# A change to a kernel

A Trainium2 kernel in raw Bass. Each change is traced through the code before it is run; then its result is given, and at the end why.

## The inputs

From the reference program:

~~~python
D_MODEL = 1024
BATCH = 1
SEQ = 256
DEPTH = 2
N_MIXERS = 2
N_MLSTM_LAYERS = (DEPTH + N_MIXERS - 1) // N_MIXERS
N_ATTN_LAYERS = DEPTH // N_MIXERS
MLSTM_HEADS = 4
MLSTM_QK_DIM = D_MODEL // (2 * MLSTM_HEADS)
MLSTM_V_DIM = D_MODEL // MLSTM_HEADS
MLSTM_CHUNK = 128
MLSTM_N_GATES = 4 * MLSTM_HEADS
MLSTM_IN_WIDTH = 2 * MLSTM_HEADS * MLSTM_QK_DIM + 2 * D_MODEL + MLSTM_N_GATES
FGATE_BIAS_LO = 3.0
FGATE_BIAS_HI = 6.0
ATTN_HEAD_DIM = 64
ATTN_Q_HEADS = D_MODEL // ATTN_HEAD_DIM
ATTN_KV_HEADS = 4
ATTN_GROUP = ATTN_Q_HEADS // ATTN_KV_HEADS
WINDOW = 128
ATTN_BLOCK = 128
ATTN_IN_WIDTH = (ATTN_Q_HEADS + 2 * ATTN_KV_HEADS) * ATTN_HEAD_DIM
ROPE_THETA = 10000.0
D_FF = -(-(8 * D_MODEL) // (3 * 256)) * 256
EPS = 1e-6
DEPTH_2 = 1
N_META = 16
BLOCK_Q = 128
RMS_EPS = 1e-6
MLA_HEADS = 16
MLA_Q_RANK = 256
MLA_KV_RANK = 128
MLA_NOPE_DIM = 64
MLA_ROPE_DIM = 32
MLA_V_DIM = 64
MLA_WIDTH = MLA_HEADS * MLA_V_DIM
FOX_HEADS = 16
FOX_HEAD_DIM = 64
def setup_inputs(seed=0):
    out = dict(first_inputs(seed))
    for name, value in second_inputs(seed + 1).items():
        if name != "x":
            out[name + "_2"] = value
    return out
def setup_inputs(seed=0):
    import zlib
    import numpy as np
    out = dict(_drawn_inputs(seed))
    spreads = {}
    factors = {'mlstm_norm_w': 3.129, 'attn_sink': 40.634, 'norm_ffn_w': 3.12}
    for name, (base, spread) in spreads.items():
        noise = np.random.default_rng([zlib.crc32(name.encode()), seed]).standard_normal(out[name].shape)
        drawn = base * np.exp(spread * noise) if base else spread * noise
        out[name] = __import__('jax').numpy.asarray(drawn.astype(out[name].dtype))
    for name, factor in factors.items():
        out[name] = (out[name] * factor).astype(out[name].dtype)
    return out
~~~

## The kernel

This version passes the check below. Parts that the changes do not touch are left out, as marked.

~~~python
from contextlib import ExitStack
import numpy as np
import concourse.bass as bass
from concourse import mybir
from concourse.alu_op_type import AluOpType as ALU
F32 = mybir.dt.float32
F32R = mybir.dt.float32r
I32 = mybir.dt.int32
ACT = mybir.ActivationFunctionType
AX = mybir.AxisListType.X
P = 128
R = 2
S = P * R
M = 16
L = M + S
D = 1024
KT = D // P
CH = 512
# ... lines 19 to 22 left out
HD = 64
NH = 16
FB = 11
TWO_PI = 2.0 * np.pi
# ... lines 27 to 33 stand in the diff
PC = {}
_at = 0
for _name, _n in (("norm_mix0", 8), ("norm_mix1", 8), ("norm_ffn0", 8), ("norm_ffn1", 8), ("mlstm_norm", 8),
                  ("pre_norm", 8), ("q_norm", 2), ("kv_norm", 1), ("b_gate", 4), ("fox_b", 1), ("inv_freq", 1),
                  ("sign", 1), ("sink", 16)):
# ... lines 39 to 41 left out
L0_CONST = 2 * P + H0 * P
# ... lines 43 to 48 stand in the diff
    keys += [(n, c, r) for n in ("mv", "mo", "mout") for c in range(2) for r in range(R)]
# ... lines 50 to 53 left out
    keys += [("ffn1", f, r) for f in range(FB) for r in range(R)]
# ... lines 55 to 79 stand in the diff
        ("fk", 3): C_FK, ("fk", 7): C_FK + 1, ("fq", 3): C_FQ, ("fq", 7): C_FQ + 1}
for _name, _c in (("mv", C_MV), ("mo", C_MO), ("mout", C_MOUT), ("aout", C_AOUT), ("zm", C_ZM), ("brm", C_BRM),
                  ("ga", C_GA), ("zf", C_ZF), ("brf", C_BRF), ("gb", C_GB), ("out", C_OUT)):
    for _j in range(2):
# ... lines 84 to 91 stand in the diff
    ST[_name] = _at
# ... lines 93 to 99 stand in the diff
            return ctx.enter_context(nc.sbuf_tensor(name, shape, dt))
        def sem(name):
# ... lines 102 to 107 stand in the diff
        s_raw = sb("s_raw", [P, 2, D])
# ... lines 109 to 115 left out
        ident = sb("ident", [P, P])
# ... lines 117 to 122 left out
        def ar(off, *shape):
            n = int(np.prod(shape))
            v = arena[:, off:off + n]
            names = "abcd"[:len(shape)]
            if len(shape) == 1:
                return v
            return v.rearrange(f"p ({' '.join(names)}) -> p {' '.join(names)}", **dict(zip(names[1:], shape[1:])))
        def pcol(name, k=0, n=1):
            return par[:, PC[name] + k:PC[name] + k + n]
        y_hi = s_hi[:, :, :].rearrange("p a b -> p (a b)").rearrange("p (k t) -> p k t", k=KT)
        y_lo = s_lo[:, :, :].rearrange("p a b -> p (a b)").rearrange("p (k t) -> p k t", k=KT)
# ... lines 134 to 137 left out
        XN = ar(4224, R, D)
# ... lines 139 to 154 left out
        aqT, akT, a_v, a_mask = ar(0, 8, S), ar(2048, 2, S), ar(2560, R, S), ar(3072, R, S)
        cosT, sinT, a_o = ar(3584, S), ar(3840, S), ar(6272, R, D)
        a_sw, a_tmp, ang = ar(8320, 2, S), ar(8832, 2, S), ar(9344, 3, S)
        pos_i = ar(11648, S).bitcast(I32)
        a_sm, a_pt = ar(10112, 2, R, S), ar(11136, 4, P)
        fkT, fqT, f_v, f_vm = ar(0, 8, L), ar(2176, 8, S), s_raw[:, :, :], ar(6272, D)
        kT, v_m, v_mm = ar(7296, NH, L), ar(11648, R, D), ar(13696, D)
        o_fox, y_mix = ar(7296, R, D), ar(9344, R, D)
        q_h, sm, pt = ar(14720, 2, S), ar(15232, 2, 416), ar(16064, 640)
        b2c, b2k = ar(16704, L + S), ar(15232, L + P)
        c_mask, q_tab, k_tab, k_sum = b2c[:, 0:L], b2c[:, L:], b2k[:, 0:L], b2k[:, L:]
        cn, cqn = ar(0, 3, KC0), ar(1392, 3, 384)
# ... lines 167 to 173 stand in the diff
        w_hi_ok, w_lo_ok = sem("w_hi_ok"), sem("w_lo_ok")
        s_landed = [sem("s_landed0"), sem("s_landed1")]
        s_hi_ok, s_lo_ok, s_used = sem("s_hi_ok"), sem("s_lo_ok"), sem("s_used")
        acc_ready = [sem("acc_ready0"), sem("acc_ready1")]
        acc_free = [sem("acc_free0"), sem("acc_free1")]
        tp_ready, st_hi_ok, st_lo_ok = sem("tp_ready"), sem("st_hi_ok"), sem("st_lo_ok")
# ... lines 180 to 188 left out
        def landed(i):
            return 16 * (i + 1)
        block = ctx.enter_context(nc.Block())
        gr_ok, fa_ok, fe_ok, rows_ok, mc_ps, mc_ok = (sem(n) for n in ("gr_ok", "fa_ok", "fe_ok", "rows_ok", "mc_ps", "mc_ok"))
        kn_ps, kn_ok, bc_ps, t_ok, in_ps, ei_ok = (sem(n) for n in ("kn_ps", "kn_ok", "bc_ps", "t_ok", "in_ps", "ei_ok"))
        s0_ps, wt_ok, sd_ok, kw_ok, c_ps, c_ok, qi_ok = (sem(n) for n in ("s0_ps", "wt_ok", "sd_ok", "kw_ok", "c_ps", "c_ok", "qi_ok"))
        n_ps, rd_ok, hf_ok, n_done, hs_ok, va_ok = (sem(n) for n in ("n_ps", "rd_ok", "hf_ok", "n_done", "hs_ok", "va_ok"))
        ang_ok, tab_ok, sw_ok, rot_ok = (sem(n) for n in ("ang_ok", "tab_ok", "sw_ok", "rot_ok"))
# ... lines 197 to 206 stand in the diff
            def main_half(c, g):
                dst = w_raw[:, g, :, :].rearrange("p k n -> p (k n)")
                sp.dma_start(dst, w_main[c, g]).then_inc(w_landed[g], 16)
# ... lines 210 to 251 left out
        def _(pool):
# ... lines 253 to 259 left out
            pool.dma_start(a_mask, c_l1.rearrange("p (r s) -> p r s", r=R)).then_inc(c1_landed, 16)
            pool.dma_start(pos_i[:, :], pos_d.to_broadcast([P, S])).then_inc(pos_landed, 16)
            pool.wait_ge(h_ready, 3)
            pool.dma_start(b2c, c_b2[:, 0:L + S]).then_inc(c2_landed, 16)
# ... lines 264 to 284 stand in the diff
        def _(pe):
# ... lines 286 to 318 left out
# ... lines 319 to 331 stand in the diff
                        ins = pe.transpose(b[:, M + r * P:M + (r + 1) * P], src(r, k), ident[:, :])
                    ins.then_inc(tp_ready, 1)
            def st_wait(name, k=None):
                pe.wait_ge(st_lo_ok, ST[name] + (ST_TILES[name] if k is None else k + 1))
# ... lines 336 to 436 left out
                def turn(f):
                    for r in range(R):
                        pe.wait_ge(acc_free[(n0 + r) % 2], (n0 + r) // 2 + f + 1)
                    for ks in range(2):
                        for r in range(R):
                            ins = pe.transpose(bank[2][:, ks * S + r * P:ks * S + (r + 1) * P],
                                               ffn_nat[:, 1, r, ks * P:(ks + 1) * P], ident[:, :])
                    ins.then_inc(g_tp, 1)
# ... lines 445 to 477 left out
            def a_scores(n):
# ... lines 479 to 494 stand in the diff
                                           a_sm[:, n % 2, r, kt * P:(kt + 1) * P], ident[:, :])
# ... lines 496 to 517 stand in the diff
# ... lines 518 to 551 left out
            def mla_query(n):
                b = acc_wait(("uq", n))
                u = U_Q + n // 4
                pe.wait_ge(s_lo_ok, u + 1)
                for ks in range(2):
                    a = ks * CH + (n % 4) * P
# ... lines 558 to 572 stand in the diff
                pe.transpose(bank[5][:, 2 * P:3 * P], s_[:, 2 * M + 2 * P:416], ident[:, :])
                pe.transpose(bank[6][0:M, 0:P], s_[:, 0:M], ident[:, :])
                pe.transpose(bank[6][0:M, P:2 * P], s_[:, M + P:2 * M + P], ident[:, :]).then_inc(pt_ps, 1)
            def values(n, v, vm):
                pe.wait_ge(pt_ok, n + 1)
                pe.wait_ge(ptm_ok, n - A2 + 1)
                pe.wait_ge(o_ok, n)
                pe.matmul(bank[7][:, 0:HD], pt[0:M, 384:384 + P], vm, start=True, stop=False)
                pe.matmul(bank[7][:, 0:HD], pt[:, 0:P], v(0), start=False, stop=True)
                pe.matmul(bank[7][:, HD:2 * HD], pt[0:M, 384 + P:640], vm, start=True, stop=False)
                pe.matmul(bank[7][:, HD:2 * HD], pt[:, P:2 * P], v(0), start=False, stop=False)
                pe.matmul(bank[7][:, HD:2 * HD], pt[:, 2 * P:3 * P], v(1), start=False, stop=True).then_inc(o_ps, 1)
            def rider(key, half):
                kind = key[0]
                if kind in ("fk", "fq"):
                    b = key[1]
                    c = (C_FK if kind == "fk" else C_FQ) + b // 4
                    part_b(c, key, b % 4, 0 if kind == "fk" else M)
                    return
                c = {"fv": C_FV, "zm": C_ZM, "brm": C_BRM, "ga": C_GA, "zf": C_ZF, "brf": C_BRF, "gb": C_GB,
                     "out": C_OUT}[kind] + key[1]
                t = (2, 0, 1)[key[2]] if kind == "fv" else key[2]
                y = kind in ("brm", "brf", "out")
                part_a(c, key, t, 4 * half, 4 * half + 4, sh=y_hi if y else x_hi, sl=y_lo if y else x_lo,
                       moved=M if y else 0)
            def riders(keys, half):
                if len(keys) == 2:
# ... lines 600 to 638 stand in the diff
# ... lines 639 to 643 left out
        def _(act):
            def split_main(c, slot):
                for g in range(2):
                    act.wait_ge(w_landed[g], 16 * c + 16)
                    act.activation(w_hi[:, slot, 4 * g:4 * g + 4, :], w_raw[:, g, :, :], ACT.Copy).then_inc(w_hi_ok, 1)
            def split_side(u, after=None):
                act.wait_ge(s_landed[u % 2], 16 * (u // 2 + 1))
                if after is not None:
                    act.wait_ge(acc_ready[USE[after] % 2], USE[after] // 2 + 1)
                act.activation(s_hi[:, u % 2, :], s_raw[:, u % 2, :], ACT.Copy).then_inc(s_hi_ok, 1)
            def acc_in(key):
                n = USE[key]
                act.wait_ge(acc_ready[n % 2], n // 2 + 1)
                return acc[n % 2]
            def freed(ins, key):
                ins.then_inc(acc_free[USE[key] % 2], 1)
                if key in LAST and LAST[key] + 2 < N_CHUNKS:
                    split_main(LAST[key] + 2, LAST[key] % 2)
# ... lines 662 to 673 stand in the diff
                act.drain()
                act.activation(stat[:, 16:16 + n], stat[:, 16:16 + n], ACT.Exp, scale=-0.5).then_inc(root_ok, 1)
            def sums(name, src, after, value, meta=None):
                act.wait_ge(after, value)
# ... lines 678 to 756 left out
                def gate(f):
                    for r in range(R):
                        act.wait_ge(acc_ready[(n0 + r) % 2], (n0 + r) // 2 + f + 1)
                        act.activation(ffn_nat[:, 0, r, :], acc[(n0 + r) % 2][:, 0:256], ACT.Silu).then_inc(silu_ok, 1)
# ... lines 761 to 804 left out
            def exps(n, tiles, s0, sink=None):
                act.wait_ge(nm_ok, n + 1)
                for r in range(R):
                    ins = act.activation(tiles(r), tiles(r), ACT.Exp, bias=small[:, s0 + 2 + r:s0 + 3 + r],
                                         accum_out=small[:, s0 + 4 + r:s0 + 5 + r])
# ... lines 810 to 817 stand in the diff
# ... lines 818 to 847 left out
            for i, t in enumerate((2, 0, 1)):
                for cc in range(2):
                    if t == 2:
                        carry(v_mm[0:M, cc * CH:(cc + 1) * CH], ("uv", i, cc), rows=M)
                    else:
# ... lines 853 to 872 stand in the diff
                        act.wait_ge(s_lo_ok, N_UNITS)
                    cols = slice(key[1] * CH, (key[1] + 1) * CH)
                    if key[2] == 0:
# ... lines 876 to 885 stand in the diff
                    gate_in(key)
            def meta_turned(n):
# ... lines 888 to 917 stand in the diff
# ... lines 918 to 920 left out
        def _(dve):
# ... lines 922 to 929 left out
            def after_key(key):
                if key in LAST and LAST[key] + 2 < N_CHUNKS:
                    rest_main(LAST[key] + 2, LAST[key] % 2)
            def acc_in(key):
# ... lines 934 to 944 stand in the diff
                        ins = dve.scalar_tensor_tensor(out=lo(k), in0=src, scalar=scale(k), in1=hi(k),
                                                       op0=ALU.mult, op1=ALU.subtract)
                    ins.then_inc(st_lo_ok, 1)
# ... lines 948 to 1170 left out
            def rotated(i, key, out):
# ... lines 1172 to 1176 left out
                dve.tensor_tensor(out, a_tmp[:, i % 2, :], a_sw[:, i % 2, :], ALU.add).then_inc(rot_ok, 1)
                after_key(key)
            for b in range(2):
                rotated(b, ("ak", b), akT[:, b, :])
# ... lines 1181 to 1187 stand in the diff
                for r in range(R):
# ... lines 1189 to 1192 left out
                if sink is None:
# ... lines 1194 to 1200 stand in the diff
                    dve.tensor_tensor(den, den, small[:, s0 + 6:s0 + 8], ALU.add)
                    dve.drain()
# ... lines 1203 to 1223 stand in the diff
            scaled_rows(h).then_inc(xn_ready, 1)
# ... lines 1225 to 1243 left out
            fr = [f_row[0:NH, i, :] for i in range(4)]
# ... lines 1245 to 1251 left out
            dve.wait_ge(f2_ok, 1)
            dve.drain()
            dve.scalar_tensor_tensor(out=fr[1], in0=fr[0], scalar=0.0, in1=fr[2], op0=ALU.min, op1=ALU.subtract)
# ... lines 1255 to 1261 stand in the diff
                    b = acc_in(("uk", p))
                    dve.tensor_copy(kT[0:64, 2 * p, :], b[0:64, 0:L])
                    dve.tensor_copy(kT[0:64, 2 * p + 1, :], b[64:P, 0:L]).then_inc(acc_free[USE[("uk", p)] % 2], 1)
            rest_side(U_Q)
# ... lines 1266 to 1336 stand in the diff
# ... lines 1337 to 1342 left out
def main_chunks(i):
    def cols(w, idx=None):
# ... lines 1345 to 1366 left out
# ... lines 1367 to 1373 stand in the diff
HEADS = [8 * g + j + 4 * e for g in range(2) for j in range(4) for e in range(2)]
def side_units(i):
    g = i["mlstm_w_in"][0][:, 3072:]
    gates = np.zeros((D, P), g.dtype)
# ... lines 1378 to 1429 left out
def kernel(**inputs):
# ... lines 1431 to 1434 left out
    rows = np.stack([np.broadcast_to(i["norm_final_w"], (P, D)), np.broadcast_to(i["post_norm_g_2"][0], (P, D))])
# ... lines 1436 to 1440 left out
# ... lines 1441 to 1448 stand in the diff
~~~

## The check

Each version is built for the chip and then run in the instruction-level simulator with its race detector on. The run must end, and the outputs must be finite and agree with the reference within bounds. A version can fail by a data race, a semaphore race, a deadlock, NaN or inf, wrong values, a read of memory that it has not written, or a refusal by the build. The simulator fills memory that was never written with NaN and refuses most reads of bytes that still belong to an earlier tile.

## Change 1, to the kernel above

~~~diff
--- before.py
+++ after.py
@@ -27,7 +27,7 @@
 C_MQ, C_MK, C_MV, C_MO, C_MOUT = 0, 1, 2, 4, 6
 C_FFN = (8, 24)
 C_AKV, C_AQ, C_AOUT = 19, 20, 22
-C_C0, C_FK, C_FQ, C_FV, C_ZM, C_BRM, C_GA, C_ZF, C_BRF, C_GB, C_OUT = 35, 36, 38, 40, 42, 44, 46, 48, 50, 52, 54
+C_C0, C_FK, C_FQ, C_FV, C_ZM, C_GA, C_BRM, C_ZF, C_GB, C_BRF, C_OUT = 35, 36, 38, 40, 42, 44, 46, 48, 50, 52, 54
 N_CHUNKS = 56
 U_GATES, U_DOWN, U_K, U_V, U_Q = 0, (1, 23), 45, 46, 47
 N_UNITS = 51
@@ -43,6 +43,15 @@
 L1_CONST = R * S
 B2_CONST = L + S + L + P
 KC0 = 464
+def token_major(name, cs=(0, 1), ts=(0, 1)):
+    return [[(name, c, t)] for c in cs for t in ts]
+RIDERS = [[("fk", 2 * n), ("fk", 2 * n + 1)] for n in range(4)]
+RIDERS += [[("fq", 2 * n), ("fq", 2 * n + 1)] for n in range(4)]
+RIDERS += token_major("fv", ts=(0, 1, 2)) + token_major("zm")
+RIDERS += token_major("ga") + token_major("brm") + token_major("zf", (0,)) + token_major("gb", (0,))
+RIDERS += [[] for _ in range(2 * NH - len(RIDERS))]
+MLA_TURNS = {18: (0, 1), 19: (2, 3), 20: (4, 5), 21: (6, 7)}
+TAIL_KEYS = [("zf", 1, r) for r in range(R)] + [("gb", 1, r) for r in range(R)] + [("brf", c, r) for c in range(2) for r in range(R)]
 def acc_plan():
     keys = [("gates",)]
     keys += [("mq", b) for b in range(4)] + [("mk", b) for b in range(4)]
@@ -55,25 +64,14 @@
     keys += [("c0", t) for t in range(3)]
     keys += [("uk", p) for p in range(8)] + [("uv", t, c) for t in range(3) for c in range(2)]
     keys += [("uq", 0)]
-    for n in range(NH):
-        if n + 1 < NH:
-            keys.append(("uq", n + 1))
-        keys += MLA_RIDERS[n]
-    for n in range(NH):
-        keys += FOX_RIDERS[n]
-    keys += [("zf", 1, r) for r in range(R)]
-    keys += [(n, c, r) for n in ("brf", "gb", "out") for c in range(2) for r in range(R)]
+    keys += [("uq", 1), ("uq", 2)]
+    for n in range(2 * NH):
+        if n + 3 < NH:
+            keys.append(("uq", n + 3))
+        keys += RIDERS[n]
+    keys += TAIL_KEYS + [("out", c, r) for c in range(2) for r in range(R)]
     assert len(set(keys)) == len(keys)
     return {k: n for n, k in enumerate(keys)}
-MLA_RIDERS = [[("fk", 2 * n), ("fk", 2 * n + 1)] for n in range(4)]
-MLA_RIDERS += [[("fq", 2 * n), ("fq", 2 * n + 1)] for n in range(4)]
-MLA_RIDERS += [[("fv", c, t)] for c in range(2) for t in range(3)]
-MLA_RIDERS += [[("zm", 0, r)] for r in range(R)]
-FOX_RIDERS = [[("zm", 1, r)] for r in range(R)]
-FOX_RIDERS += [[("brm", c, r)] for c in range(2) for r in range(R)]
-FOX_RIDERS += [[("ga", c, r)] for c in range(2) for r in range(R)]
-FOX_RIDERS += [[("zf", 0, r)] for r in range(R)]
-FOX_RIDERS += [[], [], [], []]
 USE = acc_plan()
 ST_TILES = {"x0": 8, "m_out": 8, "f0": 8, "x1": 8, "a_out": 8, "f1": 8, "u": 8, "cqkv": 3, "o_mla": 8, "o_fox": 8, "mixed": 8}
 LAST = {("mq", 3): C_MQ, ("mk", 3): C_MK, ("av", 1): C_AKV, ("aq", 3): C_AQ, ("aq", 7): C_AQ + 1, ("c0", 2): C_C0,
@@ -84,8 +82,9 @@
         LAST[(_name, _j, 1)] = _c + _j
 for _j in range(2):
     LAST[("fv", _j, 2)] = C_FV + _j
-ZN = {k: i for i, k in enumerate([("zm", c, r) for c in range(2) for r in range(R)] + [("ga", c, r) for c in range(2) for r in range(R)]
-                                 + [("zf", c, r) for c in range(2) for r in range(R)] + [("gb", c, r) for c in range(2) for r in range(R)])}
+ZN = {k: i for i, k in enumerate([("zm", c, r) for c in range(2) for r in range(R)] + [("zf", c, r) for c in range(2) for r in range(R)])}
+def z_count(i):
+    return i + 1 + (4 if i >= 4 else 0)
 ST = {}
 _at = 0
 for _name, _n in ST_TILES.items():
@@ -93,7 +92,7 @@
     _at += _n
 Z_FINAL = 18
 RMS = {n: i for i, n in enumerate(("x0", "hs", "f0", "x1", "f1", "fin", "u", "cqkv", "post"))}
-def two_blocks(nc, w_main, w_side, params, rows, c_l0, c_l1, c_b2, ident_d, x_d, meta_d, pos_d, negcum_d, out_d):
+def two_blocks(nc, w_main, w_side, params, rows, c_l0, c_l1, c_b2, ident_d, x_d, meta_d, pos_d, out_d):
     ctx = ExitStack()
     with ctx:
         def sb(name, shape, dt=F32):
@@ -102,6 +101,9 @@
             return ctx.enter_context(nc.semaphore(name))
         bank = [ctx.enter_context(nc.psum_tensor(f"bank{i}", [P, 512], F32)) for i in range(8)]
         acc, tp = bank[0:2], bank[2:4]
+        sc_bank, o_bank = (bank[4], bank[3]), (bank[7], bank[2])
+        def tp_bank(n):
+            return bank[2] if ST["o_mla"] <= n < ST["o_fox"] + 4 else tp[n % 2]
         w_raw = sb("w_raw", [P, 2, 4, CH])
         w_hi = sb("w_hi", [P, 2, KT, CH], F32R)
         w_lo = sb("w_lo", [P, 2, KT, CH], F32R)
@@ -167,7 +169,7 @@
         hm, um = ar(13696, D), ar(11648, D)
         kp, f_row = ar(2560, L), ar(2832, 4, L)
         o_mla = XN
-        cum, mc = ar(11648, 2, 2, L), ar(12736, 2, 2, 416)
+        ncum = v_mm[64:64 + NH, 0:L]
         z_t = ffn_nat[:, :, :, :].rearrange("p a r n -> p a (r n)")
         row_g = ar(6272, D)
         w_landed = [sem("w_landed0"), sem("w_landed1")]
@@ -197,10 +199,9 @@
         sc_ps, nm_ok, p_ok, pt_ps, pt_ok, ptm_ok, o_ps, o_ok = (
             sem(n) for n in ("sc_ps", "nm_ok", "p_ok", "pt_ps", "pt_ok", "ptm_ok", "o_ps", "o_ok"))
         k_ok = sem("k_ok")
-        f_ps, f1_ok, f2_ok, ncum_ok, ncum_stored, kpe_ps, kp_ok, kr_ps = (
-            sem(n) for n in ("f_ps", "f1_ok", "f2_ok", "ncum_ok", "ncum_stored", "kpe_ps", "kp_ok", "kr_ps"))
-        cum_landed = [sem("cum_landed0"), sem("cum_landed1")]
-        mc_made, th_ok, z_ok = sem("mc_made"), sem("th_ok"), sem("z_ok")
+        f_ps, f1_ok, f2_ok, ncum_ok, kpe_ps, kp_ok, kr_ps = (
+            sem(n) for n in ("f_ps", "f1_ok", "f2_ok", "ncum_ok", "kpe_ps", "kp_ok", "kr_ps"))
+        th_ok, z_ok = sem("th_ok"), sem("z_ok")
         A1, A2, A3 = 0, NH, 2 * NH
         @block.sync
         def _(sp):
@@ -264,21 +265,6 @@
             pool.dma_start(b2k, c_b2[:, L + S:]).then_inc(c2_landed, 16)
             pool.dma_start(hm[0:M, :], meta_d).then_inc(meta_landed, 16)
             pool.dma_start(row_g, rows[0]).then_inc(rowg_landed[0], 16)
-            pool.wait_ge(ncum_ok, 1)
-            pool.dma_start(negcum_d, f_row[0:NH, 3, :]).then_inc(ncum_stored, 16)
-            pool.wait_ge(ncum_stored, 16)
-            pool.wait_ge(o_ok, A3)
-            for p in range(8):
-                if p >= 2:
-                    pool.wait_ge(nm_ok, A3 + 2 * (p - 2) + 2)
-                pool.dma_start(cum[:, p % 2, :, :],
-                               negcum_d[2 * p:2 * p + 2, :].rearrange("(a b) l -> a b l", a=1).to_broadcast([P, 2, L])
-                               ).then_inc(cum_landed[p % 2], 16)
-                pool.wait_ge(cum_landed[p % 2], landed(p // 2))
-                for t, (a, b, k0) in enumerate(((0, M + P, P), (M + P, 416, 0))):
-                    pool.tensor_tensor(mc[:, p % 2, :, a:b], cum[:, p % 2, :, 0:b - a],
-                                       c_mask[:, k0:L].rearrange("p (a l) -> p a l", a=1).to_broadcast([P, 2, b - a]),
-                                       ALU.add).then_inc(mc_made, 1)
             pool.wait_ge(o_ok, 3 * NH)
             pool.dma_start(row_g, rows[1]).then_inc(rowg_landed[1], 16)
         @block.tensor
@@ -319,13 +305,13 @@
             def evacuated(*keys):
                 for key in keys:
                     pe.wait_ge(acc_free[USE[key] % 2], USE[key] // 2 + 1)
-            def to_stationary(name, src, sem_, value, meta=None):
+            def to_stationary(name, src, sem_, value, meta=None, ks=None):
                 pe.wait_ge(sem_, value)
-                for k in range(ST_TILES[name]):
+                for k in range(ST_TILES[name]) if ks is None else ks:
                     n = ST[name] + k
                     if n >= 2:
-                        pe.wait_ge(st_lo_ok, n - 1)
-                    b = tp[n % 2]
+                        pe.wait_ge(st_lo_ok, n if tp_bank(n) is tp_bank(n - 1) else n - 1)
+                    b = tp_bank(n)
                     if meta is not None:
                         pe.transpose(b[:, 0:M], meta(k), ident[0:M, 0:M])
                     for r in range(R):
@@ -479,16 +465,14 @@
                 a = 64 * (n % 2)
                 if n == 0:
                     pe.wait_ge(rot_ok, 10)
-                if n:
-                    pe.wait_ge(nm_ok, n)
-                for r in range(R):
-                    ins = pe.matmul(bank[4][:, r * S:(r + 1) * S], aqT[a:a + HD, n // 2, r * P:(r + 1) * P],
+                if n >= 2:
+                    pe.wait_ge(nm_ok, n - 1)
+                for r in range(R):
+                    ins = pe.matmul(sc_bank[n % 2][:, r * S:(r + 1) * S], aqT[a:a + HD, n // 2, r * P:(r + 1) * P],
                                     akT[a:a + HD, n // 8, :], start=True, stop=True)
                 ins.then_inc(sc_ps, 1)
             def a_turn(n):
                 pe.wait_ge(p_ok, n + 1)
-                if n:
-                    pe.wait_ge(pt_ok, n)
                 for r in range(R):
                     for kt in range(2):
                         ins = pe.transpose(bank[5][:, (kt * 2 + r) * P:(kt * 2 + r + 1) * P],
@@ -496,22 +480,25 @@
                 ins.then_inc(pt_ps, 1)
             def a_values(n):
                 pe.wait_ge(pt_ok, n + 1)
-                if n:
-                    pe.wait_ge(o_ok, n)
+                if n >= 2:
+                    pe.wait_ge(o_ok, n - 1)
                 else:
                     evacuated(("av", 0), ("av", 1))
                 g = 2 * (n // 8) + n % 2
                 for r in range(R):
                     for kt in range(2):
-                        ins = pe.matmul(bank[7][:, r * HD:(r + 1) * HD], a_pt[:, kt * 2 + r, :],
+                        ins = pe.matmul(o_bank[n % 2][:, r * HD:(r + 1) * HD], a_pt[:, kt * 2 + r, :],
                                         a_v[:, kt, g * HD:(g + 1) * HD], start=(kt == 0), stop=(kt == 1))
                 ins.then_inc(o_ps, 1)
+            a_scores(0)
+            a_scores(1)
             for n in range(NH + 1):
+                if n + 2 < NH:
+                    a_scores(n + 2)
+                if n:
+                    a_values(n - 1)
                 if n < NH:
-                    a_scores(n)
-                if n:
-                    a_turn(n - 1)
-                    a_values(n - 1)
+                    a_turn(n)
             to_stationary("a_out", lambda r, k: a_o[:, r, k * P:(k + 1) * P], o_ok, NH)
             st_wait("a_out")
             for c in range(2):
@@ -558,15 +545,17 @@
                     ins = mm3(b[:, 0:S], s_hi[:, u % 2, a:a + P], s_lo[:, u % 2, a:a + P],
                               cst_h[:, ks, M:L], cst_l[:, ks, M:L], ks == 0, ks == 1)
                 done(ins, ("uq", n))
-            def scores(n, q, k):
-                pe.wait_ge(nm_ok, n)
-                pe.matmul(bank[4][:, 0:M + P], q(0), k(M + P), start=True, stop=True)
-                pe.matmul(bank[4][:, M + P:416], q(1), k(L), start=True, stop=True).then_inc(sc_ps, 1)
+            def scores(n, q, k, gates=False):
+                pe.wait_ge(nm_ok, n - 1)
+                b = sc_bank[n % 2]
+                for r, (a, e) in enumerate(((0, M + P), (M + P, 416))):
+                    ins = pe.matmul(b[:, a:e], q(r), k(e - a), start=True, stop=not gates)
+                    if gates:
+                        ins = pe.matmul(b[:, a:e], ident[64:64 + NH, 64 + n - A3:65 + n - A3].to_broadcast([NH, P]),
+                                        ncum[:, 0:e - a], start=False, stop=True)
+                ins.then_inc(sc_ps, 1)
             def turn(n):
                 pe.wait_ge(p_ok, n + 1)
-                pe.wait_ge(pt_ok, n)
-                if n > A2:
-                    pe.wait_ge(ptm_ok, n - A2)
                 s_ = sm[:, n % 2, :]
                 pe.transpose(bank[5][:, 0:P], s_[:, M:M + P], ident[:, :])
                 pe.transpose(bank[5][:, P:2 * P], s_[:, 2 * M + P:2 * M + 2 * P], ident[:, :])
@@ -600,39 +589,56 @@
                     rider(keys[half], 0)
                 elif keys:
                     rider(keys[0], half)
-            mla_query(0)
-            for n in range(NH):
-                if n == 0:
-                    pe.wait_ge(k_ok, 1)
-                    evacuated(("uk", 6), ("uk", 7))
-                evacuated(("uq", n))
-                scores(A2 + n, lambda r: q_h[:, n % 2, r * P:(r + 1) * P], lambda e: kT[:, n, 0:e])
-                if n + 1 < NH:
-                    mla_query(n + 1)
-                riders(MLA_RIDERS[n], 0)
+            def head_scores(n):
+                if n < NH:
+                    evacuated(("uq", n))
+                    scores(A2 + n, lambda r: q_h[:, n % 2, r * P:(r + 1) * P], lambda e: kT[:, n, 0:e])
+                else:
+                    a, i = 64 * (n % 2), (n - NH) // 2
+                    scores(A2 + n, lambda r: fqT[a:a + HD, i, r * P:(r + 1) * P], lambda e: fkT[a:a + HD, i, 0:e], True)
+            def head_values(n):
+                cols = slice(n % NH * HD, (n % NH + 1) * HD)
+                if n < NH:
+                    values(A2 + n, lambda r: v_m[:, r, cols], v_mm[0:M, cols])
+                else:
+                    values(A2 + n, lambda r: f_v[:, r, cols], f_vm[0:M, cols])
+            def o_mla_turn(k):
+                to_stationary("o_mla", lambda r, k: o_mla[:, r, k * P:(k + 1) * P], z_ok, 4, ks=(k,))
+            for n in range(3):
+                mla_query(n)
+            pe.wait_ge(k_ok, 1)
+            evacuated(("uk", 6), ("uk", 7))
+            for n in range(2):
+                head_scores(n)
+            evacuated(("uv", 2, 0), ("uv", 2, 1))
+            for n in range(2 * NH):
+                if n == NH - 2:
+                    pe.wait_ge(ncum_ok, 1)
+                if n + 2 < 2 * NH:
+                    head_scores(n + 2)
+                if n + 3 < NH:
+                    mla_query(n + 3)
+                if n == min(j for j in range(2 * NH) if RIDERS[j] and RIDERS[j][0][0] == "brm"):
+                    st_wait("o_mla")
+                riders(RIDERS[n], 0)
+                if n:
+                    head_values(n - 1)
                 turn(A2 + n)
-                riders(MLA_RIDERS[n], 1)
-                if n == 0:
-                    evacuated(("uv", 2, 0), ("uv", 2, 1))
-                values(A2 + n, lambda r: v_m[:, r, n * HD:(n + 1) * HD], v_mm[0:M, n * HD:(n + 1) * HD])
-            for n in range(NH):
-                a = 64 * (n % 2)
-                if n == 0:
-                    evacuated(("fv", 1, 1), ("fv", 1, 2))
-                if n == 2:
-                    to_stationary("o_mla", lambda r, k: o_mla[:, r, k * P:(k + 1) * P], z_ok, 4)
-                    st_wait("o_mla")
-                scores(A3 + n, lambda r: fqT[a:a + HD, n // 2, r * P:(r + 1) * P], lambda e: fkT[a:a + HD, n // 2, 0:e])
-                riders(FOX_RIDERS[n], 0)
-                turn(A3 + n)
-                riders(FOX_RIDERS[n], 1)
-                values(A3 + n, lambda r: f_v[:, r, n * HD:(n + 1) * HD], f_vm[0:M, n * HD:(n + 1) * HD])
-            for r in range(R):
+                if n in MLA_TURNS:
+                    o_mla_turn(MLA_TURNS[n][0])
+                riders(RIDERS[n], 1)
+                if n in MLA_TURNS:
+                    o_mla_turn(MLA_TURNS[n][1])
+            head_values(2 * NH - 1)
+            def o_fox_turn(ks, value):
+                to_stationary("o_fox", lambda r, k: o_fox[:, r, k * P:(k + 1) * P], z_ok, value, ks=ks)
+            o_fox_turn(range(4), 10)
+            for key in TAIL_KEYS[:4]:
                 for half in range(2):
-                    rider(("zf", 1, r), half)
-            to_stationary("o_fox", lambda r, k: o_fox[:, r, k * P:(k + 1) * P], z_ok, 12)
+                    rider(key, half)
+            o_fox_turn(range(4, 8), 12)
             st_wait("o_fox")
-            for name in ("brf", "gb", "out"):
+            for name in ("brf", "out"):
                 if name == "out":
                     to_stationary("mixed", lambda r, k: y_mix[:, r, k * P:(k + 1) * P], z_ok, 16)
                     st_wait("mixed")
@@ -662,12 +668,12 @@
             def carry(out, key, width=CH, scale=1.0, rows=P):
                 b = acc_in(key)
                 freed(act.activation(out, b[0:rows, 0:width], ACT.Copy, scale=scale), key)
-            def split_st(name, hi, scale=None, a=M):
-                for k in range(ST_TILES[name]):
+            def split_st(name, hi, scale=None, a=M, ks=None):
+                for k in range(ST_TILES[name]) if ks is None else ks:
                     n = ST[name] + k
                     act.wait_ge(tp_ready, n + 1)
                     sc = 1.0 if scale is None else scale(k)
-                    act.activation(hi(k), tp[n % 2][:, a:L], ACT.Copy, scale=sc).then_inc(st_hi_ok, 1)
+                    act.activation(hi(k), tp_bank(n)[:, a:L], ACT.Copy, scale=sc).then_inc(st_hi_ok, 1)
             def root(name, n):
                 act.wait_ge(var_ok, RMS[name] + 1)
                 act.activation(stat[:, 16:16 + n], stat[:, 8:8 + n], ACT.Ln)
@@ -810,8 +816,13 @@
                 if sink is not None:
                     ins = act.activation(small[:, s0 + 6:s0 + 8], small[:, s0 + 2:s0 + 4], ACT.Exp, bias=sink)
                 ins.then_inc(p_ok, 1)
-            for n in range(NH):
-                exps(n, lambda r: a_sm[:, n % 2, r, :], 8 * (n % 2), pcol("sink", n))
+            for n in range(-1, NH):
+                if n + 1 < NH:
+                    m = n + 1
+                    exps(m, lambda r: a_sm[:, m % 2, r, :], 8 * (m % 4), pcol("sink", m))
+                if n >= 0:
+                    act.wait_ge(pt_ps, n + 1)
+                    act.activation(a_pt[:, :, :], bank[5][:, :].rearrange("p (a b) -> p a b", a=4), ACT.Copy).then_inc(pt_ok, 1)
             split_st("a_out", x_tile(x_hi))
             for c in range(2):
                 act.wait_ge(acc_ready[USE[("aout", c, 1)] % 2], USE[("aout", c, 1)] // 2 + 1)
@@ -853,20 +864,24 @@
                         carry(v_m[:, t, cc * CH:(cc + 1) * CH], ("uv", i, cc))
             split_side(U_Q + 1, after=("uv", 2, 1))
             def gate_in(key):
-                i = ZN[key]
                 b = acc_in(key)
-                if i >= 2:
-                    act.wait_ge(z_ok, i - 1)
-                act.activation(z_t[:, i % 2, :], b[:, :], ACT.Tanh, scale=0.5).then_inc(th_ok, 1)
-                if key in LAST and LAST[key] + 2 < N_CHUNKS:
-                    split_main(LAST[key] + 2, LAST[key] % 2)
+                if key in ZN:
+                    i = ZN[key]
+                    if i >= 2:
+                        act.wait_ge(z_ok, z_count(i - 2))
+                    act.activation(z_t[:, i % 2, :], b[:, :], ACT.Tanh, scale=0.5).then_inc(th_ok, 1)
+                    if key in LAST and LAST[key] + 2 < N_CHUNKS:
+                        split_main(LAST[key] + 2, LAST[key] % 2)
+                    return
+                out = y_mix if key[0] == "ga" else XN
+                freed(act.activation(out[:, key[2], key[1] * CH:(key[1] + 1) * CH], b[:, :], ACT.Tanh, scale=0.5), key)
             def rider(key):
                 kind = key[0]
                 if kind == "fk":
                     carry(fkT[:, key[1], :], key, L)
                 elif kind == "fq":
                     if key[1] == 0:
-                        act.wait_ge(ncum_stored, 16)
+                        act.wait_ge(ncum_ok, 1)
                     carry(fqT[:, key[1], :], key, S, HD ** -0.5)
                 elif kind == "fv":
                     if key[1:] == (0, 0):
@@ -876,10 +891,10 @@
                         carry(f_vm[0:M, cols], key, rows=M)
                     else:
                         carry(f_v[:, key[2] - 1, cols], key)
-                elif kind == "brm":
-                    carry(y_mix[:, key[2], key[1] * CH:(key[1] + 1) * CH], key, scale=0.5)
-                elif kind == "brf":
-                    carry(XN[:, key[2], key[1] * CH:(key[1] + 1) * CH], key, scale=0.5)
+                elif kind in ("brm", "brf"):
+                    if key in LAST and LAST[key] + 2 < N_CHUNKS:
+                        acc_in(key)
+                        split_main(LAST[key] + 2, LAST[key] % 2)
                 elif kind == "out":
                     carry(o_fox[:, key[2], key[1] * CH:(key[1] + 1) * CH], key)
                 else:
@@ -888,30 +903,35 @@
                 act.wait_ge(pt_ps, n + 1)
                 act.wait_ge(o_ps, n)
                 act.activation(pt[0:M, 384:640], bank[6][0:M, 0:2 * P], ACT.Copy).then_inc(ptm_ok, 1)
+            def head_exps(n):
+                s_ = sm[:, n % 2, :]
+                exps(A2 + n, lambda r: s_[:, 0:M + P] if r == 0 else s_[:, M + P:416], 8 * (n % 4))
+            head_exps(0)
             for n in range(2 * NH):
-                keys = MLA_RIDERS[n] if n < NH else FOX_RIDERS[n - NH]
-                s_ = sm[:, n % 2, :]
-                exps(A2 + n, lambda r: s_[:, 0:M + P] if r == 0 else s_[:, M + P:416], 8 * (n % 2))
-                if n == NH + 2:
-                    pass
+                keys = RIDERS[n]
+                if n + 1 < 2 * NH:
+                    head_exps(n + 1)
                 if len(keys) == 2:
                     rider(keys[0])
                 meta_turned(A2 + n)
+                if n in MLA_TURNS:
+                    split_st("o_mla", lambda k: y_hi[:, k, :], ks=MLA_TURNS[n][0:1])
                 if keys:
                     rider(keys[-1])
-                if n in (3, 7):
-                    split_side(U_Q + 2 + n // 4, after=("uq", n))
-                if n == NH + 1:
-                    split_st("o_mla", lambda k: y_hi[:, k, :])
-            for r in range(R):
-                rider(("zf", 1, r))
-            split_st("o_fox", lambda k: y_hi[:, k, :])
-            for name in ("brf", "gb", "out"):
-                if name == "out":
-                    split_st("mixed", lambda k: y_hi[:, k, :])
-                for c in range(2):
-                    for r in range(R):
-                        rider((name, c, r))
+                if n in MLA_TURNS:
+                    split_st("o_mla", lambda k: y_hi[:, k, :], ks=MLA_TURNS[n][1:2])
+                if n in (1, 5):
+                    split_side(U_Q + 2 + n // 4, after=("uq", 3 + n // 4 * 4))
+            split_st("o_fox", lambda k: y_hi[:, k, :], ks=range(4))
+            for key in TAIL_KEYS[:4]:
+                rider(key)
+            split_st("o_fox", lambda k: y_hi[:, k, :], ks=range(4, 8))
+            for key in TAIL_KEYS[4:]:
+                rider(key)
+            split_st("mixed", lambda k: y_hi[:, k, :], lambda k: 0.5)
+            for c in range(2):
+                for r in range(R):
+                    rider(("out", c, r))
             act.drain()
             for r in range(R):
                 ins = act.activation(XN[:, r, :], o_fox[:, r, :], ACT.Square, accum_out=stat[:, r:r + 1])
@@ -934,11 +954,11 @@
                 n = USE[key]
                 dve.wait_ge(acc_ready[n % 2], n // 2 + 1)
                 return acc[n % 2]
-            def rest_st(name, hi, lo, scale=None, a=M):
-                for k in range(ST_TILES[name]):
+            def rest_st(name, hi, lo, scale=None, a=M, ks=None):
+                for k in range(ST_TILES[name]) if ks is None else ks:
                     n = ST[name] + k
                     dve.wait_ge(st_hi_ok, n + 1)
-                    src = tp[n % 2][:, a:L]
+                    src = tp_bank(n)[:, a:L]
                     if scale is None:
                         ins = dve.tensor_tensor(lo(k), src, hi(k), ALU.subtract)
                     else:
@@ -1181,7 +1201,8 @@
             after_key(("av", 1))
             for b in range(8):
                 rotated(2 + b, ("aq", b), aqT[:, b, :])
-            def masked(n, tiles, sources, masks, s0, scale=1.0, sink=None):
+            def masked(n, tiles, sources, masks, scale=1.0, sink=None):
+                s0 = 8 * (n % 4)
                 dve.wait_ge(sc_ps, n + 1)
                 if n >= 2:
                     dve.wait_ge(pt_ps, n - 1)
@@ -1194,7 +1215,8 @@
                     dve.tensor_scalar(nm, mx, -1.0, None, ALU.mult).then_inc(nm_ok, 1)
                 else:
                     dve.tensor_scalar(nm, mx, sink, -1.0, ALU.max, ALU.mult).then_inc(nm_ok, 1)
-            def attended(n, out, s0, sink=False):
+            def attended(n, out, sink=False):
+                s0 = 8 * (n % 4)
                 dve.wait_ge(p_ok, n + 1)
                 den = small[:, s0 + 4:s0 + 6]
                 if sink:
@@ -1203,21 +1225,17 @@
                 dve.reciprocal(small[:, s0 + 6:s0 + 8], den)
                 dve.wait_ge(o_ps, n + 1)
                 dve.drain()
-                dve.tensor_tensor(out, bank[7][:, 0:R * HD].rearrange("p (r e) -> p r e", r=R),
+                dve.tensor_tensor(out, o_bank[n % 2][:, 0:R * HD].rearrange("p (r e) -> p r e", r=R),
                                   small[:, s0 + 6:s0 + 8].rearrange("p (r e) -> p r e", e=1).to_broadcast([P, R, HD]),
                                   ALU.mult).then_inc(o_ok, 1)
             dve.wait_ge(c1_landed, 16)
-            for n in range(NH + 1):
-                if n < NH:
-                    masked(n, lambda r: a_sm[:, n % 2, r, :], lambda r: bank[4][:, r * S:(r + 1) * S],
-                           lambda r: a_mask[:, r, :], 8 * (n % 2), HD ** -0.5, pcol("sink", n))
-                if n:
-                    m = n - 1
-                    dve.wait_ge(pt_ps, m + 1)
-                    if m:
-                        dve.wait_ge(o_ps, m)
-                    dve.tensor_copy(a_pt[:, :, :], bank[5][:, :].rearrange("p (a b) -> p a b", a=4)).then_inc(pt_ok, 1)
-                    attended(m, a_o[:, :, m * HD:(m + 1) * HD], 8 * (m % 2), sink=True)
+            for n in range(-1, NH + 1):
+                if n + 1 < NH:
+                    m = n + 1
+                    masked(m, lambda r: a_sm[:, m % 2, r, :], lambda r: sc_bank[m % 2][:, r * S:(r + 1) * S],
+                           lambda r: a_mask[:, r, :], HD ** -0.5, pcol("sink", m))
+                if n >= 1:
+                    attended(n - 1, a_o[:, :, (n - 1) * HD:n * HD], sink=True)
             rest_st("a_out", x_tile(x_hi), x_tile(x_lo))
             residual("aout")
             rstd("f1", [(R, D)])
@@ -1255,7 +1273,7 @@
             dve.drain()
             dve.tensor_tensor_scan(fr[2], fr[3], fr[1], 0.0, ALU.mult, ALU.add)
             dve.drain()
-            dve.tensor_scalar(fr[3], fr[2], -1.0, None, ALU.mult).then_inc(ncum_ok, 1)
+            dve.tensor_scalar(ncum, fr[2], -1.0, None, ALU.mult).then_inc(ncum_ok, 1)
             rest_st("cqkv", x_tile(cst_h, 0), x_tile(cst_l, 0), lambda k: pcol("q_norm", k), a=0)
             for p in range(8):
                 if USE[("uk", p)] % 2 == 1:
@@ -1266,71 +1284,77 @@
             rest_side(U_Q + 1)
             def query(n):
                 b = acc_in(("uq", n))
-                dve.wait_ge(sc_ps, A2 + n - 1)
+                if n >= 2:
+                    dve.wait_ge(sc_ps, A2 + n - 1)
                 dve.tensor_tensor(q_h[:, n % 2, :], b[:, 0:S], q_tab, ALU.mult).then_inc(acc_free[USE[("uq", n)] % 2], 1)
             def gate(key):
-                if key[0] not in ("zm", "zf", "ga", "gb"):
+                if key[0] not in ("zm", "zf", "brm", "brf"):
                     return
-                i, c, r = ZN[key], key[1], key[2]
+                c, r = key[1], key[2]
                 cols = slice(c * CH, (c + 1) * CH)
-                z, t = acc[USE[key] % 2], z_t[:, i % 2, :]
-                dve.wait_ge(th_ok, i + 1)
-                if key[0] in ("zm", "zf"):
+                if key in ZN:
+                    i, z = ZN[key], acc[USE[key] % 2]
+                    t = z_t[:, i % 2, :]
+                    dve.wait_ge(th_ok, i + 1)
                     out = (o_mla if key[0] == "zm" else o_fox)[:, r, cols]
                     dve.scalar_tensor_tensor(out=t, in0=t, scalar=1.0, in1=z[:, :], op0=ALU.add,
                                              op1=ALU.mult).then_inc(acc_free[USE[key] % 2], 1)
                     dve.drain()
                     dve.scalar_tensor_tensor(out=out, in0=t, scalar=0.5, in1=out, op0=ALU.mult, op1=ALU.mult).then_inc(z_ok, 1)
                     return
-                dve.engine_nop().then_inc(acc_free[USE[key] % 2], 1)
-                if key[0] == "ga":
-                    out = y_mix[:, r, cols]
-                    dve.scalar_tensor_tensor(out=out, in0=t, scalar=1.0, in1=out, op0=ALU.add, op1=ALU.mult).then_inc(z_ok, 1)
+                b, y = acc_in(key), y_mix[:, r, cols]
+                g = y if key[0] == "brm" else XN[:, r, cols]
+                gate_key = ("ga" if key[0] == "brm" else "gb", c, r)
+                dve.wait_ge(acc_free[USE[gate_key] % 2], USE[gate_key] // 2 + 1)
+                ins = dve.scalar_tensor_tensor(out=g, in0=g, scalar=1.0, in1=b[:, :], op0=ALU.add, op1=ALU.mult)
+                ins.then_inc(acc_free[USE[key] % 2], 1)
+                if key[0] == "brm":
+                    dve.drain().then_inc(z_ok, 1)
                 else:
-                    out = y_mix[:, r, cols]
-                    dve.scalar_tensor_tensor(out=t, in0=t, scalar=1.0, in1=XN[:, r, cols], op0=ALU.add, op1=ALU.mult)
                     dve.drain()
-                    dve.tensor_tensor(out, out, t, ALU.add).then_inc(z_ok, 1)
-            query(0)
+                    dve.tensor_tensor(y, y, g, ALU.add).then_inc(z_ok, 1)
+            def head_masked(n):
+                s_ = sm[:, n % 2, :]
+                b = sc_bank[n % 2]
+                masked(A2 + n, lambda r: s_[:, 0:M + P] if r == 0 else s_[:, M + P:416],
+                       lambda r: b[:, 0:M + P] if r == 0 else b[:, M + P:416],
+                       lambda r: c_mask[:, P:L] if r == 0 else c_mask)
+            def head_out(n):
+                attended(A2 + n, (o_mla if n < NH else o_fox)[:, :, n % NH * HD:(n % NH + 1) * HD])
+            for n in range(3):
+                query(n)
+            head_masked(0)
             for n in range(2 * NH):
-                mla = n < NH
-                keys = MLA_RIDERS[n] if mla else FOX_RIDERS[n - NH]
-                s_ = sm[:, n % 2, :]
-                if mla:
-                    masks = lambda r: c_mask[:, P:L] if r == 0 else c_mask
-                else:
-                    p, e = (n - NH) // 2, n % 2
-                    dve.wait_ge(mc_made, 2 * p + 2)
-                    masks = lambda r: mc[:, p % 2, e, 0:M + P] if r == 0 else mc[:, p % 2, e, M + P:416]
-                masked(A2 + n, lambda r: s_[:, 0:M + P] if r == 0 else s_[:, M + P:416],
-                       lambda r: bank[4][:, 0:M + P] if r == 0 else bank[4][:, M + P:416], masks, 8 * (n % 2))
-                if n + 1 < NH:
-                    query(n + 1)
-                dve.wait_ge(pt_ps, A2 + n + 1)
-                dve.wait_ge(o_ps, A2 + n)
-                dve.tensor_copy(pt[:, 0:384], bank[5][:, 0:384]).then_inc(pt_ok, 1)
+                keys = RIDERS[n]
+                if n + 1 < 2 * NH:
+                    head_masked(n + 1)
+                if n + 3 < NH:
+                    query(n + 3)
                 if len(keys) == 2:
                     after_key(keys[0])
-                out = o_mla[:, :, n * HD:(n + 1) * HD] if mla else o_fox[:, :, (n - NH) * HD:(n - NH + 1) * HD]
-                attended(A2 + n, out, 8 * (n % 2))
+                if n:
+                    head_out(n - 1)
+                dve.wait_ge(pt_ps, A2 + n + 1)
+                dve.tensor_copy(pt[:, 0:384], bank[5][:, 0:384]).then_inc(pt_ok, 1)
+                if n in MLA_TURNS:
+                    rest_st("o_mla", lambda k: y_hi[:, k, :], lambda k: y_lo[:, k, :], ks=MLA_TURNS[n][0:1])
                 if keys:
                     gate(keys[-1])
                     after_key(keys[-1])
-                if n in (3, 7):
+                if n in MLA_TURNS:
+                    rest_st("o_mla", lambda k: y_hi[:, k, :], lambda k: y_lo[:, k, :], ks=MLA_TURNS[n][1:2])
+                if n in (1, 5):
                     rest_side(U_Q + 2 + n // 4)
-                if n == NH + 1:
-                    rest_st("o_mla", lambda k: y_hi[:, k, :], lambda k: y_lo[:, k, :])
-            for r in range(R):
-                gate(("zf", 1, r))
-                after_key(("zf", 1, r))
-            rest_st("o_fox", lambda k: y_hi[:, k, :], lambda k: y_lo[:, k, :])
-            for name in ("brf", "gb", "out"):
-                if name == "out":
-                    rest_st("mixed", lambda k: y_hi[:, k, :], lambda k: y_lo[:, k, :])
-                for c in range(2):
-                    for r in range(R):
-                        gate((name, c, r))
-                        after_key((name, c, r))
+            head_out(2 * NH - 1)
+            rest_st("o_fox", lambda k: y_hi[:, k, :], lambda k: y_lo[:, k, :], ks=range(4))
+            for key in TAIL_KEYS[:4]:
+                gate(key)
+                after_key(key)
+            rest_st("o_fox", lambda k: y_hi[:, k, :], lambda k: y_lo[:, k, :], ks=range(4, 8))
+            for key in TAIL_KEYS[4:]:
+                gate(key)
+                after_key(key)
+            rest_st("mixed", lambda k: y_hi[:, k, :], lambda k: y_lo[:, k, :], lambda k: 0.5)
             rstd("post", [(R, D)])
             dve.wait_ge(rowg_landed[1], 16)
             for r in range(R):
@@ -1367,7 +1391,7 @@
     cq, ckv, kpe, zm, fq, fk, fv, fl, zf, ga, gb = seg
     swap = np.concatenate([np.arange(16, 32), np.arange(16)])
     parts += cols(np.concatenate([cq, ckv, kpe, kpe[:, swap], fl], 1))
-    for m in (fk, fq, fv, zm, i["w_br_mla_2"][0], ga, zf, i["w_br_fox_2"][0], gb, i["w_out_2"][0]):
+    for m in (fk, fq, fv, zm, ga, i["w_br_mla_2"][0], zf, gb, i["w_br_fox_2"][0], i["w_out_2"][0]):
         parts += cols(m)
     assert len(parts) == N_CHUNKS
     return np.stack([k_tiles(p).reshape(P, 2, 4 * CH).transpose(1, 0, 2) for p in parts])
@@ -1441,8 +1465,7 @@
     arrays = {k: np.ascontiguousarray(v) for k, v in arrays.items()}
     nc = bacc.Bacc("TRN2", target_bir_lowering=False, num_devices=1)
     aps = [nc.dram_tensor(k, v.shape, mybir.dt.from_np(v.dtype), kind="ExternalInput").ap() for k, v in arrays.items()]
-    negcum = nc.dram_tensor("negcum_dram", (NH, L), F32, kind="Internal").ap()
     out = nc.dram_tensor("out_dram", (S, D), F32, kind="ExternalOutput").ap()
-    two_blocks(nc, *aps, negcum, out)
+    two_blocks(nc, *aps, out)
     r = run_bass_kernel_spmd(nc, [arrays], core_ids=[0])
     return r.results[0]["out_dram"].reshape(1, S, D)
~~~

### Trace

1. Hunks in order.
- Chunk constants: order becomes ZM 42, GA 44, BRM 46, ZF 48, GB 50, BRF 52; `main_chunks` is reordered to match.
- `RIDERS`, `MLA_TURNS`, `TAIL_KEYS` and `acc_plan` change; `ZN` shrinks to 8 keys and `z_count` is added.
- `negcum_d`, `cum`, `mc` and the pool DMAs go. `ncum = v_mm[64:80, 0:L]` is added.
- `sc_bank=(4,3)`, `o_bank=(7,2)` and `tp_bank` are added.
- PE: attention is pipelined two deep, gates go through an identity-column matmul, and `o_mla` turns are split over trips 18 to 21.
- ACT: `a_pt` evacuation moves here, `gate_in` changes, exps run one ahead.
- DVE: `masked`/`attended` use `8*(n%4)`, `gate` merges brm/brf, and the tail is split.

2. Key counts. RIDERS: 4 fk + 4 fq + 6 fv + 4 zm = 18, so trips 0..17. ga 18..21, brm 22..25, zf0 26,27, gb0 28,29, then 2 empty: 32. MLA_TURNS 18..21 are the ga trips. TAIL: zf1 x2, gb1 x2, brf x4. The accumulator use order in `acc_plan` is uq0, uq1, uq2, then per n: uq n+3, RIDERS[n]. PE issues the same: three `mla_query`, then each trip `mla_query(n+3)` before riders. They agree.

3. Chunk order in use: fk 36,37; fq 38,39; fv 40,41; zm 42,43; ga 44,45; brm 46,47; zf 48; gb 50 while chunk 49 (zf1) is unused until the tail. Does loading hold with only two slots? Slots go by `LAST[key] + 2` into slot `LAST % 2`. zf0 (48, slot 0) ends at trip 27 and loads chunk 50 into slot 0; gb0 uses 50 in slot 0; its end loads 52 into slot 0. zf1 uses 49 in slot 1 and loads 51; gb1 uses 51 and loads 53. brf0 is 52, brf1 53. But `w_hi_ok` and `w_landed` are counted in chunk order: `split_main(c)` waits `w_landed[g] >= 16*c+16`.

4. Split order on ACT: (zf,0,1) gives 50; (gb,0,1) gives 52; then (zf,1,1) gives 51; (gb,1,1) gives 53. So chunk 52 is split before 51. With one `w_raw` of two halves, the SP stages chunk 51 before 52; each half is overwritten only after the previous chunk has been split. What does the old order do? Old sequence: ZM 42, BRM 44, GA 46, ZF 48, BRF 50, GB 52. Old use: zf0 (48), tail zf1 (49), brf0 (50), brf1 (51): monotone. The new order is not.

5. Does this really happen? `TAIL_KEYS` begins `("zf", 1, r)`, and RIDERS has `token_major("zf", (0,)) + token_major("gb", (0,))`. `LAST` is set by `for _j in range(2): LAST[(_name, _j, 1)] = _c + _j`, with ("zf", C_ZF), ("gb", C_GB). C_ZF = 48 and C_GB = 50 are read off the tuple: C0 35, FK 36, FQ 38, FV 40, ZM 42, GA 44, BRM 46, ZF 48, GB 50, BRF 52, OUT 54. So LAST[("gb",0,1)] = 50 and `split_main(52, 0)` is issued at trip 29.

6. ACT at trip 29: rider (gb,0,1) goes to `gate_in`, not in ZN, then `freed(...)`, which runs `split_main(52, 0)`: `act.wait_ge(w_landed[0], 16*52+16)` = 848. `w_landed[0]` gets 16 per chunk for half 0, so 848 requires 53 loads, chunks 0..52, if the SP goes in chunk order. Chunk 52's load of a half waits, by any scheme that protects the half, for chunk 51's reading. Chunk 51 is split after (zf,1,1), which is later in ACT's program. ACT is stuck at 848 unless the SP loads without waiting.

7. The SP loop is left out (lines 210 to 251), and only `main_half` is printed: `sp.dma_start(dst, w_main[c, g]).then_inc(w_landed[g], 16)`. ACT is therefore stuck here if the SP guards `w_raw` per chunk, which is the likely scheme but rests on unseen lines. This is finding one: a probable hang at trip 29.

8. New bank pairing. `attended` now reads `o_bank[n % 2]`, with `o_bank = (bank[7], bank[2])`. In the first attention `a_values` writes `o_bank[n % 2]`, so that pair agrees, and `o_ok >= n-1` frees the bank from two heads back. Do the MLA and FOX heads agree? `values` is printed, and no hunk touches it: `pe.matmul(bank[7][:, 0:HD], ...)` with `pe.wait_ge(o_ok, n)`. `head_out(n)` calls `attended(A2 + n, ...)`. A2 = 16, so for odd heads DVE reads `bank[2]`, while the values sit in `bank[7]`. Odd heads get leftovers of earlier bank 2 work: finite, wrong data.

9. Is bank 2 also being written then? `tp_bank(n)` sends `o_mla` tiles to `bank[2]`. Trip 18 on PE: `head_values(17)` increments `o_ps` to A2+18; `turn(A2+18)` waits `p_ok`; `o_mla_turn(0)` waits `z_ok >= 4` and `st_lo_ok >= ST["o_mla"]` or one less, then transposes into `bank[2][:, 16:272]`. On DVE at trip 18: `head_out(17)` waits `o_ps >= A2+18`, then reads `bank[2][:, 0:128]`.

10. Does any wait put the PE write after that read?
- `z_ok` 4 comes from the zm gates at trips 14..17, before `head_out(17)`.
- `p_ok` for 18 rests on `head_masked(18)`, issued by DVE in trip 17.
- `head_values(17)` waits `pt_ok` for 17 (trip 17) and `o_ok` A2+17 (head 16's output).
- The ga rider at trip 18 needs accumulators released earlier.
- `st_lo_ok` counts old tiles for k = 0.

None reaches `head_out(17)`'s `o_ok`. Both follow `o_ps` A2+18 with nothing between. Columns 16:128 overlap on all partitions, and the Trainium skill states that two engines in one bank and quadrant at once raise a PSUM collision. Tile k = 1 is ordered, since `st_lo_ok` then follows `head_out(17)`. Trip 20 (k = 4, head 19) repeats the race. Finding two.

11. Scores: `scores` writes `sc_bank[n%2]`, waiting `nm_ok >= n-1`, i.e. head n-2 masked. `nm_ok` comes after the drained maxima, and the masked copy precedes it in DVE. `turn` drops `pt_ok`: bank 5 reuse is covered because `head_values(n-1)` waits `pt_ok` and `ptm_ok` just before `turn(n)`. Closed.

12. `small` now uses 8*(n%4), 32 columns; its size is left out. `ncum` sits at partitions 64..79 of `v_mm`, while `uv` writes only rows 0:16; the identity operand also starts at 64, so the matmul operands match. FOX scores begin at trip 14 after `ncum_ok`. The fk/fq tables are complete by trip 7. No fault shows.

13. `y_mix`: ga writes tanh, brm reads after `acc_free` of ga. XN for gb0 at trips 28, 29 overwrites `o_mla`, after `st_wait("o_mla")` at trip 22 in PE order. Closed.

14. Weighing. Trip 18's unordered DVE read and PE write of bank 2 rest wholly on printed lines and come before the probable weight-stream hang of trip 29 and before any output compare, where odd heads would be wrong. The forecast is a data race on bank 2, with the hang as the second possibility and wrong values third.

Verdict before the run: it fails with a data race (chance of passing: 3 in 100).

### Result

The version failed with a data race.

~~~text
PsumBankConflict: PSUM bank conflict (core 0): DVE READ(bank2) and the earlier PE WRITE(bank2) both use PSUM bank 2, partitions 0-31, and nothing orders them: the earlier instruction is PE instruction #4039 and engine DVE is only synchronized with PE instructions through #4032.
Prior Instruction I-3849 :  PE Matmult out=[dt.float32@bank2_set+144:[[512, 128], [1, 128]]] in=[dt.float32@ident_set:[[128, 128], [1, 128]], dt.float32@arena_set+5248:[[17232, 128], [1, 128]]] start_tensor_calc=True stop_tensor_calc=True is_transpose=True tile_size=(128, 128) tile_position=(0, 0)  update:S[tp_ready]++1
Current Instruction I-7420 : DVE TensorTensor out=[dt.float32@arena_set+7360:[[17232, 128], [1024, 2], [1, 64]]] in=[dt.float32@bank2_set:[[512, 128], [1, 128]], dt.float32@small_set+14:[[42, 128], [1, 2], [0, 64]]] op=AluOpType.mult  update:S[o_ok]++1
~~~

## Trying a fix

Steps 8 to 10 found it: `small_set+14` and `arena_set+7360` mark head 17's read; PE #4039 is `o_mla` tile 0, `r=1`. `attended` must read `bank[7]`, where `values` writes, leaving `bank[2]` to turns. Step 5's weight order is mended too: `gb` becomes 49, 51; `zf` 48, 50.

~~~diff
--- before.py
+++ after.py
@@ -28,5 +28,5 @@
 C_FFN = (8, 24)
 C_AKV, C_AQ, C_AOUT = 19, 20, 22
-C_C0, C_FK, C_FQ, C_FV, C_ZM, C_GA, C_BRM, C_ZF, C_GB, C_BRF, C_OUT = 35, 36, 38, 40, 42, 44, 46, 48, 50, 52, 54
+C_C0, C_FK, C_FQ, C_FV, C_ZM, C_GA, C_BRM, C_ZF, C_GB, C_BRF, C_OUT = 35, 36, 38, 40, 42, 44, 46, 48, 49, 52, 54
 N_CHUNKS = 56
 U_GATES, U_DOWN, U_K, U_V, U_Q = 0, (1, 23), 45, 46, 47
@@ -80,5 +80,5 @@
                   ("ga", C_GA), ("zf", C_ZF), ("brf", C_BRF), ("gb", C_GB), ("out", C_OUT)):
     for _j in range(2):
-        LAST[(_name, _j, 1)] = _c + _j
+        LAST[(_name, _j, 1)] = _c + _j * (2 if _name in ("zf", "gb") else 1)
 for _j in range(2):
     LAST[("fv", _j, 2)] = C_FV + _j
@@ -580,5 +580,5 @@
                     return
                 c = {"fv": C_FV, "zm": C_ZM, "brm": C_BRM, "ga": C_GA, "zf": C_ZF, "brf": C_BRF, "gb": C_GB,
-                     "out": C_OUT}[kind] + key[1]
+                     "out": C_OUT}[kind] + key[1] * (2 if kind in ("zf", "gb") else 1)
                 t = (2, 0, 1)[key[2]] if kind == "fv" else key[2]
                 y = kind in ("brm", "brf", "out")
@@ -1226,5 +1226,6 @@
                 dve.wait_ge(o_ps, n + 1)
                 dve.drain()
-                dve.tensor_tensor(out, o_bank[n % 2][:, 0:R * HD].rearrange("p (r e) -> p r e", r=R),
+                ob = o_bank[n % 2] if n < A2 else bank[7]
+                dve.tensor_tensor(out, ob[:, 0:R * HD].rearrange("p (r e) -> p r e", r=R),
                                   small[:, s0 + 6:s0 + 8].rearrange("p (r e) -> p r e", e=1).to_broadcast([P, R, HD]),
                                   ALU.mult).then_inc(o_ok, 1)
@@ -1395,4 +1396,5 @@
         parts += cols(m)
     assert len(parts) == N_CHUNKS
+    parts[C_GB], parts[C_ZF + 2] = parts[C_ZF + 2], parts[C_GB]
     return np.stack([k_tiles(p).reshape(P, 2, 4 * CH).transpose(1, 0, 2) for p in parts])
 HEADS = [8 * g + j + 4 * e for g in range(2) for j in range(4) for e in range(2)]
~~~

`values` waits for every earlier head's `o_ok`, so one output bank is safe, and no head reads bank 2 any more. Chunks 48 to 53 are now used and split in rising order, with alternating slots, and the swapped `parts` carry the matching weights. The risks are a left-out line that counts chunks differently, `parts` not being a list as seems likely, and a later unguarded reuse in the tail. The printed counts of `z_ok` and `st_lo_ok` close, so a pass is more likely than not. Chance of passing: 77 in 100.

The patched version passed the check.

The run passed with both mends in place; they were not tested apart, and the patched version was not run on a chip. The bank choice cures the race and gives up no part of the change. The renumbering meets a hang that rests on the left-out SP loop, and the swap guessed that `parts` is a list, which the pass bears out. "no head reads bank 2 any more" is false: with `n < A2`, odd heads still read `o_bank[n % 2]`, where `a_values` writes.

## Why change 1 failed

The rule is from the Trainium skill's PSUM page: two engines on one bank and quadrant at once collide, whether or not their columns overlap, so a wait has to order them. Before the change `attended` read `bank[7]`, guarded by `pe.wait_ge(o_ok, n)`, and the `o_mla` transposes used banks 2 and 3. On trn2 the skill gives such an overlap as a `PSUM_COLLISION` error with mostly wrong data in the colliding read.

The trace in hindsight. Steps 8 to 10 decided it: they name the very pair of the message. Recounted and found to hold: riders 18 to 21 for ga, 848 = 16*52+16, and `ST["o_mla"]` = 59.

Step 12 left the size of `small` open; the message shows a row of 42, so 32 columns fit. Steps 6 and 7 rest on the left-out SP loop: the hang at trip 29 is likely but was not run, as the race stopped the failing version first. The patched version removes the order that would bring it about, and its pass does not show whether the hang was real. The repeat race at trip 20 and the wrong values of odd heads were not run either, though both follow from the printed lines. Step 10 did not list one more repeat: after the loop, `o_fox_turn(range(4), 10)` transposes into `bank[2]` with no wait for head 31's `o_ok`, while `head_out(2 * NH - 1)` reads that bank; the same edit of `attended` removes it.

To carry over. When a shared helper's PSUM operand becomes a choice by parity, check every caller's writer for the same choice, and check which waits order the other users of each newly chosen bank.
